# Transformer stack with sparse attention, gated MLP, forget-gate attention and retention

A Trainium2 kernel in Tile, and a series of changes to it. Each change is traced through the code, then its result is given.

The kernel runs 256 tokens of width 2048 through a chain of sublayers, with the fp32 operands of most products split into a high and a low float32r part. `unit` loads a weight piece into `raw` and splits it into `h` and `l`; `gemm_w` and `gemm_x` multiply these on PE into four `acc` slots of PSUM, and ScalarE and VectorE read the results out. Many large activations share eleven slots of the `acts` pool, temporaries live in a pool per phase or in `small`, and `tr` and `at` hold mostly transposes and attention products. Softer work such as attention heads is written as generators in `beside`, advanced by one `next` per queue at each `step()`, and `need` steps until named generators have finished. Semaphores follow from the traced reads and writes of each tile, slots are given at first writes in code order per tag, and other ready work may be reordered.

## The inputs

The reference program's inputs, by name, type and shape:

~~~text
x: float32 [1, 256, 2048]
attn_norm_g: float32 [2048]
w_in: float32 [2048, 5200]
pool_w: float32 [4, 256, 256]
pool_scale: float32 [1024]
q_norm_g: float32 [128]
k_norm_g: float32 [128]
w_out: float32 [2048, 2048]
ffn_norm_g: float32 [2048]
w_up: float32 [2048, 11264]
conv_w: float32 [3, 11264]
conv_b: float32 [11264]
w_down: float32 [5632, 2048]
fox_w_in_2: float32 [1, 2048, 8208]
fox_b_f_2: float32 [1, 16]
fox_q_gain_2: float32 [1, 128]
fox_k_gain_2: float32 [1, 128]
fox_w_out_2: float32 [1, 2048, 2048]
ret_w_in_2: float32 [1, 2048, 12288]
ret_w_out_2: float32 [1, 4096, 2048]
ln_gain_2: float32 [2, 2048]
ln_bias_2: float32 [2, 2048]
~~~

## The kernel

This version passes the check below.

~~~python
import math
from contextlib import ExitStack, contextmanager
from collections import deque
from functools import partial
import numpy as np
import concourse.bass as bass
import concourse.tile as tile
from concourse import mybir
from concourse._compat import with_exitstack
from concourse.masks import make_identity
F32 = mybir.dt.float32
FR = mybir.dt.float32r
I32 = mybir.dt.int32
AF = mybir.ActivationFunctionType
OP = mybir.AluOpType
AX = mybir.AxisListType
P = 128
D = 2048
S = 256
DFF = 5632
NJ = DFF // P
EPS = 1e-6
LN_EPS = 1e-5
ALPHA = (2.0 * 2) ** 0.25
WINDOWS = (2, 4, 8, 16)
TOPK = 64
MASKED = -3.0e38
MARK = -3.3e38
BIG = 1.0e30
UE = 1024
SLOTS = 11
V = {}
def _columns():
    at = 0
    for name, n in (
        ("g_attn", 16), ("g_ffn", 16), ("pool_s", 8),
        ("gq1", 1), ("gk1", 1), ("gq2", 1), ("gk2", 1),
        ("cw", 3 * 2 * NJ), ("cb", 2 * NJ), ("bf", 16),
    ):
        V[name] = (at, n)
        at += n
    return at
NV = _columns()
C = {}
def _constants():
    at = 0
    for name, n in (("tri", 128), ("cm", 128), ("pen", 128), ("rcnt", 64), ("cos", 256), ("sin", 256)):
        C[name] = (at, n)
        at += n
    return at
NC_ = _constants()
@with_exitstack
def block(ctx: ExitStack, tc: tile.TileContext, a, out):
    nc = tc.nc
    mm = nc.tensor.matmul
    act = nc.scalar.activation
    v_ = nc.vector
    const = ctx.enter_context(tc.tile_pool(name="const", bufs=1))
    hp = ctx.enter_context(tc.tile_pool(name="hid", bufs=6))
    ap_ = ctx.enter_context(tc.tile_pool(name="acts", bufs=SLOTS))
    wp = ctx.enter_context(tc.tile_pool(name="wts", bufs=1))
    sp = ctx.enter_context(tc.tile_pool(name="small", bufs=2))
    accp = ctx.enter_context(tc.tile_pool(name="acc", bufs=4, space=bass.MemoryType.PSUM))
    trp = ctx.enter_context(tc.tile_pool(name="tr", bufs=2, space=bass.MemoryType.PSUM))
    atp = ctx.enter_context(tc.tile_pool(name="at", bufs=2, space=bass.MemoryType.PSUM))
    n_ = [0]
    def nm(s):
        n_[0] += 1
        return f"{s}_{n_[0]}"
    temps = []
    @contextmanager
    def part():
        with tc.tile_pool(name=nm("part"), bufs=2, reuse_waits="tile") as pool:
            temps.append(pool)
            yield
        temps.pop()
    def H(shape=(P, 2048), dt=F32):
        return hp.tile(list(shape), dt, tag="A", name=nm("H"))
    def A(shape=(P, 2048), dt=F32):
        return ap_.tile(list(shape), dt, tag="A", name=nm("A"))
    def T(shape, tag, bufs=2, dt=F32):
        return temps[-1].tile(list(shape), dt, tag=tag, bufs=bufs, name=nm(tag))
    def sm(shape, tag, bufs=2, dt=F32):
        return sp.tile(list(shape), dt, tag=tag, bufs=bufs, name=nm(tag))
    def acc():
        return accp.tile([P, 512], F32, tag="acc", name=nm("acc"))
    def tr():
        return trp.tile([P, 512], F32, tag="tr", name=nm("tr"))
    def at_():
        return atp.tile([P, 512], F32, tag="at", name=nm("at"))
    vec = const.tile([P, NV], F32, name="vec")
    nc.scalar.dma_start(vec, a["vecs"])
    ident = const.tile([P, P], F32, name="ident")
    make_identity(nc, ident)
    cst = const.tile([P, NC_], F32, name="cst")
    nc.scalar.dma_start(cst, a["consts"])
    ones = const.tile([P, P], F32, name="ones")
    nc.gpsimd.memset(ones, 1.0)
    def vc(name, i=0, n=1):
        o = V[name][0] + i
        return vec[:, o:o + n]
    def cc(name):
        o, n = C[name]
        return cst[:, o:o + n]
    def unit(src, slot=False):
        n = src.shape[-1]
        raw = wp.tile([P, n], F32, tag="raw", bufs=3, name=nm("raw"))
        nc.sync.dma_start(raw, src)
        if slot:
            w = A((P, 2, n), FR)
            h, l = w[:, 0], w[:, 1]
        else:
            h = wp.tile([P, n], FR, tag="wh", bufs=4, name=nm("wh"))
            l = wp.tile([P, n], FR, tag="wl", bufs=4, name=nm("wl"))
        nc.scalar.copy(h, raw)
        v_.tensor_sub(l, raw, h.bitcast(F32))
        return h, l
    beside = (deque(), deque())
    done = set()
    def add(name, gen, line=1):
        def run():
            yield from gen
            done.add(name)
        beside[line].append(run())
    def step():
        for q in beside:
            if q and next(q[0], done) is done:
                q.popleft()
    def need(*names):
        while not done.issuperset(names):
            assert any(beside)
            step()
    waiting = []
    def run_waiting(n=0):
        while len(waiting) > n:
            waiting.pop(0)()
    def gemm_w(src, k0, kt, evac, chunks, lag=0, extra=False, before=None):
        nk = 4 * len(kt)
        ku = UE // 512
        nu = nk // ku
        def job(c, u, t, h, l, ps):
            if u == 0:
                ps[t] = acc()
            for i in range(ku):
                k = u * ku + i
                xh = kt[k // 4][:, k % 4, 0, t * P:(t + 1) * P]
                xl = kt[k // 4][:, k % 4, 1, t * P:(t + 1) * P]
                hs, ls = h[:, i * 512:(i + 1) * 512], l[:, i * 512:(i + 1) * 512]
                mm(ps[t], xh, hs, start=k == 0, stop=False)
                mm(ps[t], xh, ls, start=False, stop=False)
                mm(ps[t], xl, hs, start=False, stop=k == nk - 1)
            if u == nu - 1:
                evac(c, t, ps[t])
        for c in chunks:
            ps = [None, None]
            for u in range(nu):
                if before is not None:
                    before(c, u)
                h, l = unit(src[k0 + c * nu + u], extra and u % 2 == 1)
                job(c, u, 0, h, l, ps)
                waiting.append(partial(job, c, u, 1, h, l, ps))
                run_waiting(lag)
                step()
    def both(f):
        held = {}
        def g(c, t, ps):
            held.setdefault(c, []).append(ps)
            if t:
                f(c, held.pop(c))
        return g
    def gemm_x(src, b, kt):
        return gemm_xs(src, [b], kt)[0]
    def gemm_xs(src, blocks, kt, before=None):
        ps = [acc() for _ in blocks]
        ku = UE // P
        nu = 16 // ku
        for u in range(nu):
            if before is not None and u == nu // 2:
                before()
            for b, p in zip(blocks, ps):
                h, l = unit(src[b * nu + u])
                for i in range(ku):
                    k = u * ku + i
                    x = kt[k // 4][:, k % 4]
                    xx = x.rearrange("p a t -> p (a t)")
                    if k == 15:
                        mm(p[:, 0:S], l[:, i * P:(i + 1) * P], x[:, 0], start=False, stop=False)
                    mm(p, h[:, i * P:(i + 1) * P], xx, start=k == 0, stop=k == 15)
                    if k < 15:
                        mm(p[:, 0:S], l[:, i * P:(i + 1) * P], x[:, 0], start=False, stop=False)
                step()
        return ps
    def join(ps, out_):
        b = T((P, S), "half", 2)
        nc.scalar.copy(b, ps[:, S:2 * S])
        v_.tensor_add(out_, ps[:, 0:S], b)
    def rsqrt(v, shape, eps, scale=None):
        n = shape[1]
        w = sm(shape, f"rs_w{n}")
        v_.tensor_scalar(w, v, scale if scale is not None else 1.0, eps, op0=OP.mult, op1=OP.add)
        y = sm(shape, f"rs_y{n}", dt=I32)
        v_.tensor_scalar(y, w.bitcast(I32), 1, None, op0=OP.logical_shift_right)
        v_.tensor_scalar(y, y, -1.0, float(0x5F3759DF), op0=OP.mult, op1=OP.add)
        r = y.bitcast(F32)
        for i in range(3):
            q = sm(shape, f"rs_q{n}")
            v_.tensor_mul(q, r, r)
            v_.scalar_tensor_tensor(q, q, 0.5 if i < 2 else -0.5, w, op0=OP.mult, op1=OP.mult)
            z = sm(shape, f"rs_r{n}", bufs=4)
            v_.scalar_tensor_tensor(z, q, -1.5 if i < 2 else 1.5, r, op0=OP.add, op1=OP.mult)
            r = z
        return r
    def split(dst, k, n, src):
        s = src.rearrange("p (k t) -> p k t", k=n)
        h, l = dst[:, k:k + n, 0, :], dst[:, k:k + n, 1, :]
        nc.scalar.copy(h, s)
        v_.tensor_sub(l, s, h.bitcast(F32))
    def transposed(src_t, c, ps, j):
        for t in range(2):
            nc.tensor.transpose(ps[:, j * S + t * P:j * S + (t + 1) * P], src_t[t][:, c * P:(c + 1) * P], ident)
    def transposed_k(src, ps):
        for t in range(2):
            nc.tensor.transpose(ps[:, t * P:(t + 1) * P], src[:, t * P:(t + 1) * P], ident)
    def mm3(out_, xh, xl, wh, wl, first=True, last=True):
        mm(out_, xh, wh, start=first, stop=False)
        mm(out_, xh, wl, start=False, stop=False)
        mm(out_, xl, wh, start=False, stop=last)
    def KT():
        return A((P, 4, 2, S), FR)
    def HT():
        return H((P, 4, 2, S), FR)
    ph = ExitStack()
    ph.enter_context(part())
    xt = [H() for _ in range(2)]
    hT = [HT() for _ in range(4)]
    xT = {}
    def first(c, u):
        if u == 7:
            tokens()
        i, j = divmod(u, 4)
        if j == 0:
            xT[i] = A((P, 8, S))
        src = xT[i][:, 2 * j:2 * j + 2]
        nc.sync.dma_start(src, a["xT"][:, 2 * u:2 * u + 2, :])
        for j in range(2):
            k = 2 * u + j
            g = vc("g_attn", k)
            hk = hT[k // 4][:, k % 4]
            act(hk[:, 0, :], src[:, j], AF.Copy, scale=g)
            v_.scalar_tensor_tensor(hk[:, 1, :], src[:, j], g, hk[:, 0, :].bitcast(F32), op0=OP.mult, op1=OP.subtract)
    r1 = sm((P, 2), "r1", 1)
    rb = const.tile([P, S], F32, name="rb")
    def broadcast(r, dst):
        ps = tr()
        for t in range(2):
            nc.tensor.transpose(ps[:, t * P:(t + 1) * P], r[:, t:t + 1].to_broadcast([P, P]), ident)
        nc.scalar.copy(dst, ps[:, :S])
    def factors(ss, r):
        s2 = sm((P, 2), "ssum")
        v_.tensor_reduce(s2, ss, axis=AX.X, op=OP.add)
        v_.tensor_copy(r, rsqrt(s2, (P, 2), EPS, 1.0 / D))
        broadcast(r, rb)
    def tokens():
        ss = sm((P, 2, 4), "ss")
        for t in range(2):
            nc.sync.dma_start(xt[t], a["x"][t * P:(t + 1) * P, :])
        for t in range(2):
            for i in range(4):
                junk = T((P, 512), "ps", 2)
                act(junk, xt[t][:, i * 512:(i + 1) * 512], AF.Square, accum_out=ss[:, t, i:i + 1])
        factors(ss, r1)
    v1 = {}
    def ev_v1(c, t, ps):
        if t == 0:
            v1[c] = A((P, 2, 2, 512), FR)
        act(v1[c][:, 0, t], ps, AF.Copy, scale=r1[:, t:t + 1])
        v_.scalar_tensor_tensor(v1[c][:, 1, t], ps, r1[:, t:t + 1], v1[c][:, 0, t].bitcast(F32), op0=OP.mult, op1=OP.subtract)
    gemm_w(a["w_v1"], 0, hT, ev_v1, [0], before=first)
    kw = T((P, S), "pu", 2)
    join(gemm_x(a["w_ix"], 0, hT), kw)
    v_.tensor_mul(kw, kw, rb)
    khl = T((P, 2, S), "pdd", 1, dt=FR)
    kh, kl = khl[:, 0], khl[:, 1]
    for e in range(2):
        rows = slice(64 * e, 64 * e + 64)
        nc.scalar.copy(kh[rows], kw[0:64])
        v_.tensor_sub(kl[rows], kw[0:64], kh[0:64].bitcast(F32))
    wx = sm((P, 2, 16), "wx", 1)
    r2 = sm((P, 2), "r2", 1)
    v_.tensor_scalar(r2, r1, 1.0 / 32.0, None, op0=OP.mult)
    ps = tr()
    transposed_k(kw, ps)
    for t in range(2):
        act(wx[:, t], ps[:, t * P + 64:t * P + 80], AF.Copy, scale=r2[:, t:t + 1])
    pen = T((P, 384), "pen1", 1)
    isc = T((P, 384), "pd", 1)
    def index_scores(b, qs):
        yield
        for e in range(2):
            h = 2 * b + e
            rows = slice(64 * e, 64 * e + 64)
            p = at_()
            for o, t, n in ((0, 0, P), (P, 1, S)):
                ts = slice(t * P, (t + 1) * P)
                mm(p[:, o:o + n], qs[e][:, ts], kh[:, 0:n], start=True, stop=False)
                mm(p[:, o:o + n], qs[e][rows, ts], kl[rows, 0:n], start=False, stop=True)
            rel = T((P, 384), "sm", 2)
            act(rel, p[:, :384], AF.Relu)
            for t, cols in ((0, slice(0, P)), (1, slice(P, 384))):
                w = wx[:, t, h:h + 1]
                if h == 0:
                    v_.tensor_scalar(isc[:, cols], rel[:, cols], w, None, op0=OP.mult)
                else:
                    v_.scalar_tensor_tensor(isc[:, cols], rel[:, cols], w, isc[:, cols], op0=OP.mult, op1=OP.add)
    for b in range(8):
        qx = T((P, S), "yf", 2)
        join(gemm_x(a["w_qx"], b, hT), qx)
        qs = []
        for e in range(2):
            rows, others = slice(64 * e, 64 * e + 64), slice(64 - 64 * e, 128 - 64 * e)
            q = T((P, S), "pT", 2, dt=FR)
            nc.scalar.copy(q[rows], qx[rows])
            v_.tensor_sub(q[others], qx[rows], q[rows].bitcast(F32))
            qs.append(q)
        add(("index", b), index_scores(b, qs))
    def choose():
        mneg = T((P, P), "half", 2)
        v_.tensor_scalar(mneg, cc("cm"), -MASKED, MASKED, op0=OP.mult, op1=OP.add)
        for cols, diag in ((slice(0, P), slice(0, P)), (slice(P, 384), slice(S, 384))):
            v_.tensor_mul(isc[:, diag], isc[:, diag], cc("cm"))
            v_.tensor_add(isc[:, diag], isc[:, diag], mneg)
            cur = isc[:, cols]
            for r in range(TOPK // 8):
                m8 = sm((P, 8), "m8", 4)
                v_.max(m8, cur)
                n = cols.stop - cols.start
                nxt = T((P, n), "ps", 2)
                v_.match_replace(nxt, m8, cur, MARK)
                cur = nxt
                if r % 2:
                    yield
            v_.tensor_scalar(pen[:, cols], cur, MARK, None, op0=OP.is_equal)
            v_.tensor_mul(pen[:, diag], pen[:, diag], cc("cm"))
        v_.tensor_scalar(pen, pen, -BIG, BIG, op0=OP.mult, op1=OP.add)
    add("choose", choose())
    def normed_stats(ps, tmp):
        for t in range(2):
            act(tmp[:, t], ps[t], AF.Square)
        s2 = sm((P, 8), "s2")
        v_.tensor_reduce(s2, tmp[:, 0:2].rearrange("p a (h d) -> p (a h) d", d=P), axis=AX.X, op=OP.add)
        return s2
    def factors_of(s2, scale, rin):
        c, eps = (1.0, EPS * P) if scale else (1.0 / P, EPS)
        if rin is None:
            return rsqrt(s2, (P, 8), eps, c)
        f = sm((P, 2), "rin2")
        v_.tensor_mul(f, rin, rin)
        m = sm((P, 8), "s2m")
        for t in range(2):
            v_.tensor_scalar(m[:, 4 * t:4 * t + 4], s2[:, 4 * t:4 * t + 4], f[:, t:t + 1], None, op0=OP.mult)
        r = rsqrt(m, (P, 8), eps, c)
        o = sm((P, 8), "s2o", 4)
        for t in range(2):
            v_.tensor_scalar(o[:, 4 * t:4 * t + 4], r[:, 4 * t:4 * t + 4], rin[:, t:t + 1], None, op0=OP.mult)
        return o
    def heads(src, gain, dst):
        yield
        for hp in range(2):
            p = tr()
            for j in range(2):
                transposed([src[:, 0], src[:, 1]], 2 * hp + j, p, j)
            h = dst[:, 0, 2 * hp:2 * hp + 2, :].rearrange("p h t -> p (h t)")
            l = dst[:, 1, 2 * hp:2 * hp + 2, :].rearrange("p h t -> p (h t)")
            act(h, p, AF.Copy, scale=gain)
            v_.scalar_tensor_tensor(l, p, gain, h.bitcast(F32), op0=OP.mult, op1=OP.subtract)
            yield
    def heads_q(name, ps, gain, dst, rin=None):
        tmp = A((P, 4, 512))
        for t in range(2):
            nc.scalar.copy(tmp[:, 2 + t], ps[t])
        r = factors_of(normed_stats(ps, tmp), True, rin)
        add(name, heads(tmp[:, 2:4], gain, dst))
        return r
    def heads_k(name, ps, gain, dst, rin=None):
        tmp = A((P, 4, 512))
        r = factors_of(normed_stats(ps, tmp), False, rin)
        kn = tmp[:, 2:4]
        for t in range(2):
            v_.tensor_tensor(kn[:, t].rearrange("p (h d) -> p h d", d=P), ps[t].rearrange("p (h d) -> p h d", d=P),
                             r[:, 4 * t:4 * t + 4].unsqueeze(2).to_broadcast([P, 4, P]), op=OP.mult)
        add(name, heads(kn, gain, dst))
    def scores(q, k, rq, penalty):
        p = at_()
        mm3(p[:, 0:P], q[0][:, 0:P], q[1][:, 0:P], k[0][:, 0:P], k[1][:, 0:P])
        mm3(p[:, P:384], q[0][:, P:S], q[1][:, P:S], k[0], k[1])
        s = T((P, 384), "sm", 2)
        mx = sm((P, 2), "mx", 4)
        sums = sm((P, 2), "sums", 4)
        pr = T((P, 384), "pr", 2)
        for t, cols in ((0, slice(0, P)), (1, slice(P, 384))):
            v_.scalar_tensor_tensor(s[:, cols], p[:, cols], rq[t], penalty[:, cols], op0=OP.mult, op1=OP.subtract)
            v_.tensor_reduce(mx[:, t:t + 1], s[:, cols], axis=AX.X, op=OP.max, negate=True)
            act(pr[:, cols], s[:, cols], AF.Exp, bias=mx[:, t:t + 1], accum_out=sums[:, t:t + 1])
        rs = sm((P, 2), "rsum", 4)
        v_.reciprocal(rs, sums)
        for t, cols in ((0, slice(0, P)), (1, slice(P, 384))):
            v_.tensor_scalar(pr[:, cols], pr[:, cols], rs[:, t:t + 1], None, op0=OP.mult)
        return pr
    def turned(pr):
        p = at_()
        for j in range(3):
            nc.tensor.transpose(p[:, j * P:(j + 1) * P], pr[:, j * P:(j + 1) * P], ident)
        pT = T((P, 2, 384), "pT", 2, dt=FR)
        nc.scalar.copy(pT[:, 0], p[:, :384])
        v_.tensor_sub(pT[:, 1], p[:, :384], pT[:, 0].bitcast(F32))
        return pT
    def values(pT, vv):
        o = at_()
        mm3(o[:, 0:S], vv(0, 0), vv(1, 0), pT[:, 0, 0:S], pT[:, 1, 0:S], last=False)
        mm3(o[:, P:S], vv(0, 1), vv(1, 1), pT[:, 0, S:384], pT[:, 1, S:384], first=False)
        return o[:, 0:S]
    def attention(qk, rq, vv, penalty, after, needs):
        while not done.issuperset(needs):
            yield
        pr = {}
        for i in range(5):
            if i < 4:
                q, k = ([x[:, j, i] for j in range(2)] for x in qk)
                pr[i] = scores(q, k, [rq[:, 4 * t + i:4 * t + i + 1] for t in range(2)], penalty(i))
            yield
            if i:
                pT = turned(pr.pop(i - 1))
                yield
                after(i - 1, values(pT, lambda j, s: vv[:, j, s, (i - 1) * P:i * P]))
            else:
                yield
    yT = [None, None, None, None]
    qk1 = {}
    rq1 = {}
    def ev_q1(c, ps):
        qk1["q", c] = A((P, 2, 4, S), FR)
        rq1[c] = heads_q(("q1", c), ps, vc("gq1"), qk1["q", c], r1)
    def ev_k1(c, ps):
        qk1["k", c] = A((P, 2, 4, S), FR)
        heads_k(("k1", c), ps, vc("gk1"), qk1["k", c], r1)
    def attn1(c):
        yT[2 + c] = KT()
        add(("attn1", c), attention((qk1["q", c], qk1["k", c]), rq1[c], v1[c], lambda i: pen,
                                    lambda i, o: split(yT[2 + c], i, 1, o),
                                    ["choose", ("q1", c), ("k1", c)]), 0)
    gemm_w(a["w_v1"], 0, hT, ev_v1, [1])
    for c in range(2):
        gemm_w(a["w_k1"], 0, hT, both(ev_k1), [c])
        gemm_w(a["w_q1"], 0, hT, both(ev_q1), [c])
        attn1(c)
    pw = [unit(a["pool_w"][i], True) for i in range(2048 // UE)]
    def pool_lhs(part, g, kc, db):
        o = (g * 2 + kc) * 256 + db * P
        u, i = divmod(o, UE)
        return pw[u][part][:, i:i + P]
    def pool_in(g, w):
        u = T((P, 2, S), "pu", 2)
        for i in range(2):
            join(gemm_x(a["w_u"], 2 * g + i, hT), u[:, i])
            v_.tensor_mul(u[:, i], u[:, i], rb)
        cur, step = u, 1
        while step < w:
            nxt = T((P, 2, S), "ps", 2)
            v_.tensor_copy(nxt[:, :, 0:step], cur[:, :, 0:step])
            v_.tensor_add(nxt[:, :, step:], cur[:, :, step:], cur[:, :, 0:S - step])
            cur, step = nxt, 2 * step
        d = T((P, 2, S), "pd", 1)
        v_.scalar_tensor_tensor(d, cur, 1.0 / w, u, op0=OP.mult, op1=OP.subtract)
        rc = cc("rcnt")[:, 16 * g:16 * g + w].unsqueeze(1).to_broadcast([P, 2, w])
        v_.tensor_tensor(d[:, :, 0:w], cur[:, :, 0:w], rc, op=OP.mult)
        v_.tensor_sub(d[:, :, 0:w], d[:, :, 0:w], u[:, :, 0:w])
        dd = T((P, 2, 2, S), "pdd", 1, dt=FR)
        split(dd, 0, 2, d.rearrange("p a t -> p (a t)"))
        return dd
    def pool_out(g, dd):
        for db in range(2):
            ps = acc()
            for kc in range(2):
                if kc == 1:
                    mm(ps[:, 0:S], pool_lhs(1, g, kc, db), dd[:, kc, 0], start=False, stop=False)
                mm(ps, pool_lhs(0, g, kc, db), dd[:, kc].rearrange("p a t -> p (a t)"), start=kc == 0, stop=kc == 1)
                if kc == 0:
                    mm(ps[:, 0:S], pool_lhs(1, g, kc, db), dd[:, kc, 0], start=False, stop=False)
            f = vc("pool_s", 2 * g + db)
            b = T((P, S), "half", 2)
            act(b, ps[:, S:], AF.Copy, scale=f)
            y = T((P, S), "yf", 2)
            v_.scalar_tensor_tensor(y, ps[:, 0:S], f, b, op0=OP.mult, op1=OP.add)
            split(yT[g // 2], 2 * (g % 2) + db, 1, y)
    yT[1], yT[0] = KT(), KT()
    dd = None
    for g in (3, 2, 1, 0):
        nxt = pool_in(g, WINDOWS[g])
        if g < 3:
            pool_out(g + 1, dd)
        dd = nxt
    ss2 = sm((P, 2, 4), "ss")
    rf = sm((P, 2), "r1", 1)
    hT = [HT() for _ in range(4)]
    def ev_out1(c, t, ps):
        xs = xt[t][:, c * 512:(c + 1) * 512]
        v_.tensor_add(xs, ps, xs)
        junk = T((P, 512), "ps", 2)
        act(junk, xs, AF.Square, accum_out=ss2[:, t, c:c + 1])
        if t:
            add(("h", c), hidden(c))
    def hidden(c):
        yield
        for j in range(4):
            k = 4 * c + j
            if j % 2 == 0:
                p = tr()
            transposed(xt, k, p, j % 2)
            o = p[:, (j % 2) * S:(j % 2 + 1) * S]
            g = vc("g_ffn", k)
            act(hT[c][:, j, 0, :], o, AF.Copy, scale=g)
            v_.scalar_tensor_tensor(hT[c][:, j, 1, :], o, g, hT[c][:, j, 0, :].bitcast(F32), op0=OP.mult, op1=OP.subtract)
        if c == 3:
            yield
            factors(ss2, rf)
    def ready1(c, u):
        if c == 0 and u == 3:
            pool_out(0, dd)
        if c == 0 and u == 6:
            need(("attn1", 1))
    need(("attn1", 0))
    gemm_w(a["w_out"], 0, [yT[2], yT[1], yT[0], yT[3]], ev_out1, range(4), before=ready1)
    ph.close()
    ph.enter_context(part())
    gT = [KT() for _ in range(NJ // 4)]
    def conv(ps, f):
        u = T((P, S), "cu", 2)
        join(ps, u)
        v_.tensor_mul(u, u, rb)
        c = T((P, S), "cc", 4)
        w = [vc("cw", j * 2 * NJ + f) for j in range(3)]
        v_.tensor_scalar(c, u, w[2], vc("cb", f), op0=OP.mult, op1=OP.add)
        v_.scalar_tensor_tensor(c[:, 1:], u[:, :S - 1], w[1], c[:, 1:], op0=OP.mult, op1=OP.add)
        v_.scalar_tensor_tensor(c[:, 2:], u[:, :S - 2], w[0], c[:, 2:], op0=OP.mult, op1=OP.add)
        return c
    ps = gemm_xs(a["w_up"], [0, 1], hT, before=lambda: need(("h", 3)))
    for j in range(NJ):
        gate = conv(ps[0], j)
        sg = T((P, S), "yf", 2)
        act(sg, gate, AF.Silu)
        val = conv(ps[1] if j == 0 else gemm_x(a["w_up"], 2 * j + 1, hT), NJ + j)
        v_.tensor_mul(val, sg, val)
        split(gT[j // 4], j % 4, 1, val)
        if j + 1 < NJ:
            ps = [gemm_x(a["w_up"], 2 * j + 2, hT)]
    hT = [HT() for _ in range(4)]
    def ev_down(c, t, ps):
        xs = xt[t][:, c * 512:(c + 1) * 512]
        v_.tensor_add(xs, ps, xs)
        if t:
            add(("x", c), hidden2(c))
    def hidden2(c):
        yield
        for j in range(0, 4, 2):
            p = tr()
            for i in range(2):
                transposed(xt, 4 * c + j + i, p, i)
            split(hT[c], j, 2, p)
    gemm_w(a["w_down"], 0, gT, ev_down, range(4))
    ph.close()
    ph.enter_context(part())
    v2 = {}
    def ev_v2(c, t, ps):
        if t == 0:
            v2[c] = A((P, 2, 2, 512), FR)
        nc.scalar.copy(v2[c][:, 0, t], ps)
        v_.tensor_sub(v2[c][:, 1, t], ps, v2[c][:, 0, t].bitcast(F32))
    need(("x", 2))
    gemm_w(a["w_v2"], 0, hT, ev_v2, [0], before=lambda c, u: need(("x", 3)) if u == 6 else None)
    fT = T((P, S), "yf", 2)
    join(gemm_x(a["w_f"], 0, hT), fT)
    cs = sm((P, 2, 16), "cs", 1)
    def forget():
        yield
        ps = tr()
        transposed_k(fT, ps)
        zf = sm((P, 2, 16), "zf", 1)
        for t in range(2):
            v_.tensor_add(zf[:, t], ps[:, t * P:t * P + 16], vc("bf", 0, 16))
        z = zf.rearrange("p a b -> p (a b)")
        ab = sm((P, 32), "fa", 1)
        v_.scalar_tensor_tensor(ab, z, -1.0, z, op0=OP.mult, op1=OP.max)
        ex = sm((P, 32), "fe", 1)
        act(ex, ab, AF.Exp, scale=-1.0)
        s1 = sm((P, 32), "fs", 1)
        v_.tensor_scalar(s1, ex, 2.0, None, op0=OP.add)
        v_.reciprocal(s1, s1)
        v_.tensor_mul(s1, s1, ex)
        sq_ = sm((P, 32), "fq2", 1)
        v_.tensor_mul(sq_, s1, s1)
        pl = sm((P, 32), "fp", 1)
        v_.tensor_scalar(pl, sq_, 1.0 / 15.0, None, op0=OP.mult)
        for d in (13.0, 11.0, 9.0, 7.0, 5.0, 3.0):
            v_.scalar_tensor_tensor(pl, pl, 1.0 / d, sq_, op0=OP.add, op1=OP.mult)
        v_.scalar_tensor_tensor(pl, pl, 1.0, s1, op0=OP.add, op1=OP.mult)
        lf = sm((P, 2, 16), "lf", 1)
        v_.tensor_scalar(lf.rearrange("p a b -> p (a b)"), z, 0.0, None, op0=OP.min)
        v_.scalar_tensor_tensor(lf.rearrange("p a b -> p (a b)"), pl, -2.0, lf.rearrange("p a b -> p (a b)"), op0=OP.mult, op1=OP.add)
        yield
        p = tr()
        mm(p[:, 0:16], cc("tri"), lf[:, 0], start=True, stop=True)
        mm(p[:, 16:32], ones, lf[:, 0], start=True, stop=False)
        mm(p[:, 16:32], cc("tri"), lf[:, 1], start=False, stop=True)
        nc.scalar.copy(cs.rearrange("p a b -> p (a b)"), p[:, :32])
    add("forget", forget())
    qk2 = {}
    rq2 = {}
    def ev_q2(c, ps):
        qk2["q", c] = A((P, 2, 4, S), FR)
        rq2[c] = heads_q(("q2", c), ps, vc("gq2"), qk2["q", c])
    def ev_k2(c, ps):
        qk2["k", c] = A((P, 2, 4, S), FR)
        heads_k(("k2", c), ps, vc("gk2"), qk2["k", c])
    def penalty2(h):
        p = at_()
        for t in range(2):
            nc.tensor.transpose(p[:, t * P:(t + 1) * P], cs[:, t, h:h + 1].to_broadcast([P, P]), ident)
        pe = T((P, 384), "pe", 2)
        v_.scalar_tensor_tensor(pe[:, 0:P], p[:, 0:P], cs[:, 0, h:h + 1], cc("pen"), op0=OP.subtract, op1=OP.add)
        v_.tensor_scalar(pe[:, P:S], p[:, 0:P], cs[:, 1, h:h + 1], None, op0=OP.subtract)
        v_.scalar_tensor_tensor(pe[:, S:384], p[:, P:S], cs[:, 1, h:h + 1], cc("pen"), op0=OP.subtract, op1=OP.add)
        return pe
    oT = {}
    def attn2(c):
        oT[c] = T((P, 4, S), "o2", 2)
        add(("attn2", c), attention((qk2["q", c], qk2["k", c]), rq2[c], v2[c], lambda i: penalty2(4 * c + i),
                                    lambda i, o: nc.scalar.copy(oT[c][:, i], o),
                                    ["forget", ("q2", c), ("k2", c)]), 0)
    yT = [None] * 4
    def gate2(c):
        g4 = T((P, 4, S), "g4", 1)
        for i in range(4):
            join(gemm_x(a["w_g2"], 4 * c + i, hT), g4[:, i])
        act(g4, g4, AF.Silu)
        yT[c] = KT()
        def gated():
            while ("attn2", c) not in done:
                yield
            v_.tensor_mul(oT[c], oT[c], g4)
            for i in range(0, 4, 2):
                split(yT[c], i, 2, oT[c][:, i:i + 2].rearrange("p a t -> p (a t)"))
        add(("y2", c), gated())
    gemm_w(a["w_v2"], 0, hT, ev_v2, range(1, 4))
    for c in range(4):
        gemm_w(a["w_k2"], 0, hT, both(ev_k2), [c])
        gemm_w(a["w_q2"], 0, hT, both(ev_q2), [c])
        attn2(c)
        if c:
            gate2(c - 1)
    gate2(3)
    LAG = 7
    def ev_ln(stt, then):
        def f(c, t, ps):
            xs = xt[t][:, c * 512:(c + 1) * 512]
            v_.scalar_tensor_tensor(xs, xs, ALPHA, ps, op0=OP.mult, op1=OP.add)
            v_.bn_stats(stt[:, t, c], xs)
            if c == 3:
                mv = sm((P, 2), "mv")
                v_.bn_aggr(mv, stt[:, t])
                then(t, mv[:, 0:1], rsqrt(mv[:, 1:2], (P, 1), LN_EPS))
        return f
    hT = [HT() for _ in range(4)]
    def ln0(t, mu, r):
        ts = slice(t * P, (t + 1) * P)
        for c in range(4):
            cols = slice(c * 512, (c + 1) * 512)
            xs = xt[t][:, cols]
            v_.scalar_tensor_tensor(xs, xs, mu, gb0[:, cols], op0=OP.subtract, op1=OP.mult)
            v_.scalar_tensor_tensor(xs, xs, r, bb0[:, cols], op0=OP.mult, op1=OP.add)
            p = tr()
            for j in range(4):
                js = slice(j * P, (j + 1) * P)
                nc.tensor.transpose(p[:, js], xs[:, js], ident)
            p = p.rearrange("p (k t) -> p k t", k=4)
            nc.scalar.copy(hT[c][:, :, 0, ts], p)
            v_.tensor_sub(hT[c][:, :, 1, ts], p, hT[c][:, :, 0, ts].bitcast(F32))
    st = sm((P, 2, 4, 6), "st")
    ev = ev_ln(st, ln0)
    need(("y2", 2))
    gemm_w(a["w_out2"], 0, yT, ev, range(3), before=lambda c, u: need(("y2", 3)) if c == 0 and u == 6 else None)
    ph.close()
    ph.enter_context(part())
    gb0, bb0 = T((P, D), "gb0", 1), T((P, D), "bb0", 1)
    nc.scalar.dma_start(gb0, a["ln"][0:1, :].to_broadcast([P, D]))
    nc.scalar.dma_start(bb0, a["ln"][2:3, :].to_broadcast([P, D]))
    gemm_w(a["w_out2"], 0, yT, ev, [3], lag=LAG, extra=True)
    v3 = {}
    def ev_v3(c, t, ps):
        if t == 0:
            v3[c] = A((P, 2, 2, 512), FR)
        nc.scalar.copy(v3[c][:, 0, t], ps)
        v_.tensor_sub(v3[c][:, 1, t], ps, v3[c][:, 0, t].bitcast(F32))
    gemm_w(a["w_v3"], 0, hT, ev_v3, [0], lag=LAG, extra=True)
    gemm_w(a["w_v3"], 0, hT, ev_v3, range(1, 8))
    ph.close()
    ph.enter_context(part())
    def rotary(b):
        o = T((P, 2, S), "rot", 2)
        tt = T((P, 2, S), "rt", 2)
        for i in range(2):
            join(gemm_x(a["w_qk3"], b + i, hT), tt[:, i])
        m = T((P, S), "rm", 2)
        v_.tensor_mul(o[:, 0], tt[:, 0], cc("cos"))
        v_.tensor_mul(m, tt[:, 1], cc("sin"))
        v_.tensor_sub(o[:, 0], o[:, 0], m)
        m = T((P, S), "rm", 2)
        v_.tensor_mul(o[:, 1], tt[:, 0], cc("sin"))
        v_.tensor_mul(m, tt[:, 1], cc("cos"))
        v_.tensor_add(o[:, 1], o[:, 1], m)
        r = T((P, 2, 2, S), "rhl", 2, dt=FR)
        nc.scalar.copy(r[:, 0], o)
        v_.tensor_sub(r[:, 1], o, r[:, 0].bitcast(F32))
        return r
    yT = [None] * 8
    ys = {}
    def retain(h, q, k, dec):
        yield
        yield
        p = at_()
        for i in range(2):
            mm3(p[:, 0:S], k[:, 0, i, 0:P], k[:, 1, i, 0:P], q[:, 0, i], q[:, 1, i], first=i == 0, last=i == 1)
        for i in range(2):
            mm3(p[:, S:384], k[:, 0, i, P:S], k[:, 1, i, P:S], q[:, 0, i, P:S], q[:, 1, i, P:S], first=i == 0, last=i == 1)
        w = T((P, 384), "pw3", 1)
        v_.tensor_mul(w, p[:, :384], dec)
        pt = T((P, 2, 384), "pT3", 2, dt=FR)
        nc.scalar.copy(pt[:, 0], w)
        v_.tensor_sub(pt[:, 1], w, pt[:, 0].bitcast(F32))
        yield
        yield
        vh = v3[h]
        o = [at_(), at_()]
        mm3(o[0], pt[:, 0, 0:P], pt[:, 1, 0:P], vh[:, 0, 0], vh[:, 1, 0])
        mm3(o[1], pt[:, 0, P:S], pt[:, 1, P:S], vh[:, 0, 0], vh[:, 1, 0], last=False)
        mm3(o[1], pt[:, 0, S:384], pt[:, 1, S:384], vh[:, 0, 1], vh[:, 1, 1], first=False)
        mv = sm((P, 2, 2), "mv")
        s6 = sm((P, 2, 6), "s6")
        for t in range(2):
            v_.bn_stats(s6[:, t], o[t])
            v_.bn_aggr(mv[:, t], s6[:, t])
        vr = sm((P, 2), "vr")
        v_.tensor_copy(vr, mv[:, :, 1])
        r = rsqrt(vr, (P, 2), EPS)
        ys[h] = A((P, 4, 512))
        for t in range(2):
            v_.tensor_scalar(ys[h][:, t], o[t], mv[:, t, 0:1], r[:, t:t + 1], op0=OP.subtract, op1=OP.mult)
    def ev_g3(h, t, ps):
        if t == 0:
            need(("retain", h))
        y, sg = ys[h][:, t], ys[h][:, 2 + t]
        act(sg, ps, AF.Silu)
        v_.tensor_mul(y, y, sg)
        if t:
            yT[h] = KT()
            add(("y3", h), turn3(h))
    def turn3(h):
        y = ys.pop(h)
        yield
        for j in range(0, 4, 2):
            p = tr()
            for i in range(2):
                transposed([y[:, 0], y[:, 1]], j + i, p, i)
            split(yT[h], j, 2, p)
            yield
    for h in range(8):
        dec = T((P, 384), "dec", 2)
        nc.scalar.dma_start(dec, a["decay"][h])
        q = rotary(4 * h)
        k = rotary(4 * h + 2)
        add(("retain", h), retain(h, q, k, dec))
        gemm_w(a["w_g3"], 0, hT, ev_g3, [h])
    gb, bb = H(), H()
    nc.scalar.dma_start(gb, a["ln"][1:2, :].to_broadcast([P, D]))
    nc.scalar.dma_start(bb, a["ln"][3:4, :].to_broadcast([P, D]))
    def ln1(t, mu, r):
        for c in range(4):
            cols = slice(c * 512, (c + 1) * 512)
            xs = xt[t][:, cols]
            v_.scalar_tensor_tensor(xs, xs, mu, gb[:, cols], op0=OP.subtract, op1=OP.mult)
            v_.scalar_tensor_tensor(xs, xs, r, bb[:, cols], op0=OP.mult, op1=OP.add)
            nc.sync.dma_start(out[t * P:(t + 1) * P, cols], xs)
    st = sm((P, 2, 4, 6), "st")
    ev = ev_ln(st, ln1)
    need(("y3", 6))
    gemm_w(a["w_out3"], 0, yT, ev, range(3), before=lambda c, u: need(("y3", 7)) if c == 0 and u == 14 else None)
    gemm_w(a["w_out3"], 0, yT, ev, [3], lag=LAG, extra=True)
    run_waiting()
    ph.close()
def _w(w, ku=UE // 512):
    k, n = w.shape
    return np.ascontiguousarray(
        w.reshape(k // (P * ku), ku, P, n // 512, 512).transpose(3, 0, 2, 1, 4).reshape(-1, P, ku * 512)
    )
def _x(w, ku=UE // P):
    k, n = w.shape
    return np.ascontiguousarray(
        w.reshape(k // (P * ku), ku, P, n // P, P).transpose(3, 0, 2, 1, 4).reshape(-1, P, ku * P)
    )
def _pad(w):
    return np.concatenate([w, np.zeros((w.shape[0], P - w.shape[1]), w.dtype)], axis=1)
def _col(v):
    return v.reshape(-1, P).T
def _tables():
    f = np.float32
    i = np.arange(P)
    cst = np.zeros((P, NC_), f)
    def put(name, x):
        o, n = C[name]
        cst[:, o:o + n] = x
    put("tri", (i[:, None] <= i[None, :]).astype(f))
    put("cm", (i[None, :] <= i[:, None]).astype(f))
    put("pen", np.where(i[None, :] <= i[:, None], 0.0, BIG).astype(f))
    rc = np.ones((4, 16), f)
    for g, w in enumerate(WINDOWS):
        rc[g] = 1.0 / np.minimum(np.arange(16) + 1, w).astype(f)
    put("rcnt", np.broadcast_to(rc.reshape(1, 64), (P, 64)))
    inv = np.power(f(10000.0), -np.arange(0, 256, 2, dtype=f) / f(256.0)).astype(f)
    ang = (np.arange(S, dtype=f)[None, :] * inv[:, None]).astype(f)
    put("cos", np.cos(ang))
    put("sin", np.sin(ang))
    lg = np.log1p(-np.exp2(-5.0 - np.arange(8, dtype=np.float64)))
    t = np.arange(S)
    dt = t[None, :] - i[:, None]
    d0 = np.where(dt >= 0, np.exp(np.maximum(dt, 0)[None] * lg[:, None, None]), 0.0)
    dec = np.concatenate([d0, d0[:, :, :P]], axis=2) / 16.0
    return cst, dec.astype(f)
_OUT = ("out_dram", (S, D))
def kernel(**inputs):
    import concourse.bacc as _bacc
    import concourse.tile as _tile
    from concourse.bass_utils import run_bass_kernel_spmd as _run
    g = {k: np.asarray(v) for k, v in inputs.items()}
    w_in = g["w_in"]
    arrays = {"x": np.ascontiguousarray(g["x"].reshape(S, D))}
    arrays["xT"] = np.ascontiguousarray(arrays["x"].T.reshape(16, P, S).transpose(1, 0, 2))
    arrays["w_u"] = _x(w_in[:, 0:1024])
    arrays["w_q1"] = _w(w_in[:, 1024:2048])
    arrays["w_k1"] = _w(w_in[:, 2048:3072])
    arrays["w_v1"] = _w(w_in[:, 3072:4096])
    arrays["w_qx"] = _x(w_in[:, 4096:5120])
    arrays["w_ix"] = _x(_pad(w_in[:, 5120:5200]))
    pw = g["pool_w"].reshape(4, 2, P, 256).transpose(2, 0, 1, 3).reshape(P, 2048)
    arrays["pool_w"] = np.ascontiguousarray(pw.reshape(P, 2048 // UE, UE).transpose(1, 0, 2))
    w_out = g["w_out"]
    arrays["w_out"] = _w(np.concatenate([w_out[1024:1536], w_out[512:1024], w_out[:512], w_out[1536:]], axis=0))
    up = g["w_up"].reshape(D, 2, NJ, P).transpose(0, 2, 1, 3).reshape(D, 2 * DFF)
    arrays["w_up"] = _x(up)
    arrays["w_down"] = _w(g["w_down"])
    fox = g["fox_w_in_2"][0]
    arrays["w_q2"] = _w(fox[:, 0:2048])
    arrays["w_k2"] = _w(fox[:, 2048:4096])
    arrays["w_v2"] = _w(fox[:, 4096:6144])
    arrays["w_g2"] = _x(fox[:, 6144:8192])
    arrays["w_f"] = _x(_pad(fox[:, 8192:8208]))
    arrays["w_out2"] = _w(g["fox_w_out_2"][0])
    ret = g["ret_w_in_2"][0]
    qk = np.stack([ret[:, 0:2048].reshape(D, 8, 256), ret[:, 2048:4096].reshape(D, 8, 256)], axis=2)
    arrays["w_qk3"] = _x(qk.reshape(D, 4096))
    arrays["w_v3"] = _w(ret[:, 4096:8192])
    arrays["w_g3"] = _w(ret[:, 8192:12288])
    arrays["w_out3"] = _w(g["ret_w_out_2"][0])
    vec = np.zeros((P, NV), np.float32)
    def put(name, x):
        o, n = V[name]
        vec[:, o:o + n] = x
    put("g_attn", _col(g["attn_norm_g"]))
    put("g_ffn", _col(g["ffn_norm_g"]))
    put("pool_s", _col(g["pool_scale"]))
    put("gq1", g["q_norm_g"].reshape(P, 1))
    put("gk1", g["k_norm_g"].reshape(P, 1))
    put("gq2", g["fox_q_gain_2"].reshape(P, 1))
    put("gk2", g["fox_k_gain_2"].reshape(P, 1))
    put("cw", np.concatenate([_col(g["conv_w"][j]) for j in range(3)], axis=1))
    put("cb", _col(g["conv_b"]))
    put("bf", np.broadcast_to(g["fox_b_f_2"].reshape(1, 16), (P, 16)))
    arrays["vecs"] = vec
    arrays["ln"] = np.ascontiguousarray(np.concatenate([g["ln_gain_2"], g["ln_bias_2"]], axis=0))
    arrays["consts"], arrays["decay"] = _tables()
    nc = _bacc.Bacc("TRN2", target_bir_lowering=False, num_devices=1, dynamic_dma_scratch_size=1024)
    ins, feeds = {}, {}
    for name, x in arrays.items():
        feeds[f"in_{name}"] = x
        ins[name] = nc.dram_tensor(f"in_{name}", x.shape, F32, kind="ExternalInput").ap()
    out = nc.dram_tensor(_OUT[0], _OUT[1], F32, kind="ExternalOutput").ap()
    with _tile.TileContext(nc) as tc:
        block(tc, ins, out)
    r = _run(nc, [feeds], core_ids=[0])
    return r.results[0][_OUT[0]].reshape(1, S, D)
~~~

## The check

Each version is built for the chip and then run in the instruction-level simulator with its race detector on. The run must end, and the outputs must be finite and agree with the reference within bounds. A version can fail by a data race (a PSUM bank conflict among them), a semaphore race, a deadlock, NaN or inf, wrong values, a read of memory that it has not written, or a refusal by the build. The simulator fills memory that was never written with NaN and refuses most reads of bytes that still belong to an earlier tile. Tile gives a tile its slot at its first write; tiles of one tag take their slots in the order in which the code first writes them, while other ready work may be reordered; a deadlock over slots is found when the kernel is built.

## Change 1, to the kernel above

~~~diff
--- before.py
+++ after.py
@@ -235,13 +235,16 @@
     hT = [HT() for _ in range(4)]
     xT = {}
     def first(c, u):
-        if u == 7:
-            tokens()
+        if u == 6:
+            nc.scalar.dma_start(cst, a["consts"])
+            add("tokens", tokens())
         i, j = divmod(u, 4)
         if j == 0:
             xT[i] = A((P, 8, S))
         src = xT[i][:, 2 * j:2 * j + 2]
         nc.sync.dma_start(src, a["xT"][:, 2 * u:2 * u + 2, :])
+        if u == 0:
+            nc.scalar.dma_start(vec, a["vecs"])
         for j in range(2):
             k = 2 * u + j
             g = vc("g_attn", k)
@@ -262,17 +265,21 @@
         broadcast(r, rb)
     def tokens():
         ss = sm((P, 2, 4), "ss")
-        for t in range(2):
-            nc.sync.dma_start(xt[t], a["x"][t * P:(t + 1) * P, :])
-        for t in range(2):
-            for i in range(4):
+        for i in range(4):
+            for t in range(2):
+                cols = slice(i * 512, (i + 1) * 512)
+                nc.sync.dma_start(xt[t][:, cols], a["x"][t * P:(t + 1) * P, cols])
                 junk = T((P, 512), "ps", 2)
-                act(junk, xt[t][:, i * 512:(i + 1) * 512], AF.Square, accum_out=ss[:, t, i:i + 1])
+                act(junk, xt[t][:, cols], AF.Square, accum_out=ss[:, t, i:i + 1])
+                yield
         factors(ss, r1)
     v1 = {}
     def ev_v1(c, t, ps):
+        add(("v1", c, t), values1(c, t, ps))
+    def values1(c, t, ps):
         if t == 0:
             v1[c] = A((P, 2, 2, 512), FR)
+        yield
         act(v1[c][:, 0, t], ps, AF.Copy, scale=r1[:, t:t + 1])
         v_.scalar_tensor_tensor(v1[c][:, 1, t], ps, r1[:, t:t + 1], v1[c][:, 0, t].bitcast(F32), op0=OP.mult, op1=OP.subtract)
     gemm_w(a["w_v1"], 0, hT, ev_v1, [0], before=first)
@@ -892,7 +899,8 @@
         feeds[f"in_{name}"] = x
         ins[name] = nc.dram_tensor(f"in_{name}", x.shape, F32, kind="ExternalInput").ap()
     out = nc.dram_tensor(_OUT[0], _OUT[1], F32, kind="ExternalOutput").ap()
-    with _tile.TileContext(nc) as tc:
-        block(tc, ins, out)
+    with _tile.TileContext(nc, schedule_with_timeline_sim=True) as tc:
+        with tc.manual_schedule(engines={mybir.EngineType.PE}):
+            block(tc, ins, out)
     r = _run(nc, [feeds], core_ids=[0])
     return r.results[0][_OUT[0]].reshape(1, S, D)
~~~

The change runs `tokens` as a stepped generator loading `x` in column pieces, defers the `v1` evacuation into `values1`, reloads `vec` and `cst`, and fixes PE to program order. Two things are to be checked: whether `factors` has written `r1` and `rb` before the code for `kw` and `r2` reads them, and whether the `acc` tiles held for `values1` are released in an order PE can follow.

`tokens` has eight `yield`s, so `factors(ss, r1)` runs on the ninth `next`. Two steps of `w_v1` chunk 0 and two of `w_ix` make four before `v_.tensor_mul(kw, kw, rb)` and `r2` are traced, so these read `rb` and `r1` unwritten. That fault shows only in a run; a slot deadlock stops the build first. The two `acc` tiles held for `values1` are read by ScalarE and VectorE using `r1`, which is computed without PE, so they close no circle.

The last call, `gemm_w(a["w_out3"], 0, yT, ev, [3], lag=LAG, extra=True)`, decides. Eight `yT` tiles and odd units 1, 3 and 5 fill the eleven `acts` slots. Unit 7's `nc.scalar.copy(h, raw)` needs a twelfth.

With `LAG = 7`, PE's order is the `t` 0 jobs of units 0 to 7, then `t` 1 of unit 0, `t` 0 of unit 8, `t` 1 of unit 1. That last job frees unit 1 and `yT[0]`, but stands behind unit 7's job, which waits for `h`. Unit 8 likewise lacks a `wh`, and units 7, 8 and 9 fill `raw`.

Verdict: it deadlocks.

Result: the version deadlocked.

~~~text
DeadlockException: Deadlock detected!
Tile A_3954_20372 (needed by I-20373, InstTensorCopy from kernel.py::115) is waiting for a slot of tag 'A' of pool 'acts' (bufs=11); all of that tag's slots are held by A_3155_16271, A_3244_16716, A_3333_17161, A_3422_17606, A_3511_18051, A_3600_18496, A_3689_18941, A_3778_19386, A_3939_20303, A_3944_20326, A_3949_20349.
Tile raw_3961_20423 (needed by I-20424, InstDMACopy from kernel.py::108) is waiting for a slot of tag 'raw' of pool 'wts' (bufs=3); all of that tag's slots are held by raw_3953_20370, raw_3956_20388, raw_3959_20406.
Tile wh_3957_20390 (needed by I-20392, InstTensorCopy from kernel.py::115) is waiting for a slot of tag 'wh' of pool 'wts' (bufs=4); all of that tag's slots are held by wh_3935_20290, wh_3941_20314, wh_3946_20337, wh_3951_20360.
[cut]
~~~

## Change 2, to the kernel above

This one passes the check and is taken as given; a later change starts from it.

~~~diff
--- before.py
+++ after.py
@@ -1,7 +1,8 @@
 import math
-from contextlib import ExitStack, contextmanager
+from contextlib import ExitStack, contextmanager, nullcontext
 from collections import deque
 from functools import partial
+from itertools import cycle
 import numpy as np
 import concourse.bass as bass
 import concourse.tile as tile
@@ -60,6 +61,7 @@
     ap_ = ctx.enter_context(tc.tile_pool(name="acts", bufs=SLOTS))
     wp = ctx.enter_context(tc.tile_pool(name="wts", bufs=1))
     sp = ctx.enter_context(tc.tile_pool(name="small", bufs=2))
+    dp = ctx.enter_context(tc.tile_pool(name="dram", bufs=1, space=bass.MemoryType.DRAM))
     accp = ctx.enter_context(tc.tile_pool(name="acc", bufs=4, space=bass.MemoryType.PSUM))
     trp = ctx.enter_context(tc.tile_pool(name="tr", bufs=2, space=bass.MemoryType.PSUM))
     atp = ctx.enter_context(tc.tile_pool(name="at", bufs=2, space=bass.MemoryType.PSUM))
~~~

## Change 3, on top of change 2

~~~diff
--- before.py
+++ after.py
@@ -136,7 +136,7 @@
     def run_waiting(n=0):
         while len(waiting) > n:
             waiting.pop(0)()
-    def gemm_w(src, k0, kt, evac, chunks, lag=0, extra=False, before=None):
+    def gemm_w(src, k0, kt, evac, chunks, lag=0, extra=None, before=None, behind=None):
         nk = 4 * len(kt)
         ku = UE // 512
         nu = nk // ku
@@ -156,9 +156,10 @@
         for c in chunks:
             ps = [None, None]
             for u in range(nu):
+                with tc.issue_after(behind) if behind is not None and u > 1 else nullcontext():
+                    h, l = unit(src[k0 + c * nu + u], extra if u % 2 else None)
                 if before is not None:
                     before(c, u)
-                h, l = unit(src[k0 + c * nu + u], extra and u % 2 == 1)
                 job(c, u, 0, h, l, ps)
                 waiting.append(partial(job, c, u, 1, h, l, ps))
                 run_waiting(lag)
~~~

The change calls `unit` ahead of the `before` hook in `gemm_w`, adds an optional `behind` that wraps it in `issue_after`, and passes `extra` itself as the slot argument on odd `u`. Two things are to be checked: whether the `raw`, `wh` and `wl` slots claimed before the hook can be freed without the hook's work, and whether existing `extra` values select the same buffers in `unit`.

The calls with a `before` hook are `w_v1` chunk 0, `w_out`, `w_v2` chunk 0, and `range(3)` of `w_out2` and `w_out3`. None passes `lag`, so both jobs of a unit are traced before the next unit. The hooks load `xT`, write `hT`, run `tokens` or `pool_out(0, dd)`, or step queued generators through `need`. None of this calls `unit`: `pool_out` reads `pw`, loaded earlier. Hook work therefore takes no `raw`, `wh` or `wl` slot, while a unit's slots wait only on the splits and jobs of earlier units, which are traced, hooks included, before that unit. Every wait points backwards in the code.

Callers pass `extra=True` or nothing. On odd `u`, `True` enters `if slot:` and takes an `acts` tile; on even `u`, or with the default `None`, `wh` and `wl` are used. The calls with `extra=True` have no hook, so their order of units and jobs is unchanged. No caller passes `behind`, so `nullcontext()` is always entered. Each product reads the same buffers as in the version it starts from.

Verdict: it passes the check.

Result: the version passed the check.

## Change 4, to the kernel above

~~~diff
--- before.py
+++ after.py
@@ -892,7 +892,8 @@
         feeds[f"in_{name}"] = x
         ins[name] = nc.dram_tensor(f"in_{name}", x.shape, F32, kind="ExternalInput").ap()
     out = nc.dram_tensor(_OUT[0], _OUT[1], F32, kind="ExternalOutput").ap()
-    with _tile.TileContext(nc) as tc:
-        block(tc, ins, out)
+    with _tile.TileContext(nc, schedule_with_timeline_sim=True) as tc:
+        with tc.manual_schedule(engines={mybir.EngineType.PE}):
+            block(tc, ins, out)
     r = _run(nc, [feeds], core_ids=[0])
     return r.results[0][_OUT[0]].reshape(1, S, D)
~~~

The change turns on `schedule_with_timeline_sim` and traces `block` under `manual_schedule` for PE, so that PE instructions keep program order. Two things are to be checked: whether the `acc`, `tr` and `at` tiles can each get a slot without PE waiting on its own later instructions, and whether the lagged jobs in `waiting` free the `wh`, `wl` and `acts` slots that earlier-placed PE work needs.

A `gemm_w` chunk takes two of the four `acc` slots, and its `evac` readers run on ScalarE or VectorE. Each `tr` or `at` tile is read by those engines with no `yield` between taking it and reading it; `retain` reads `p` before taking two `o` tiles of the two `at` slots. No circle stands here.

In `gemm_w(a["w_out3"], 0, yT, ev, [3], lag=LAG, extra=True)` there are sixteen units. Eight `yT` tiles leave three of eleven `acts` slots, taken by units 1, 3 and 5; units 0, 2, 4 and 6 take all four `wh`. `run_waiting(lag)` pops unit 0's `t` 1 job only after unit 7's `t` 0 job, and unit 1's only after unit 8's `t` 0 job.

Unit 7's `nc.scalar.copy(h, raw)` needs a twelfth `acts` slot. Unit 1's tile and `yT[0]` are both released by unit 1's `t` 1 job, which PE's order puts behind unit 7's `t` 0 job, and that job waits for `h`. Unit 8's `wh` waits for unit 0's `t` 1 job, also behind. Units 7, 8 and 9 hold the three `raw` slots, so unit 10 stalls too.

Verdict: it deadlocks.

Result: the version deadlocked.

~~~text
DeadlockException: Deadlock detected!
Tile A_3954_20364 (needed by I-20365, InstTensorCopy from kernel.py::115) is waiting for a slot of tag 'A' of pool 'acts' (bufs=11); all of that tag's slots are held by A_3155_16263, A_3244_16708, A_3333_17153, A_3422_17598, A_3511_18043, A_3600_18488, A_3689_18933, A_3778_19378, A_3939_20295, A_3944_20318, A_3949_20341.
Tile raw_3961_20415 (needed by I-20416, InstDMACopy from kernel.py::108) is waiting for a slot of tag 'raw' of pool 'wts' (bufs=3); all of that tag's slots are held by raw_3953_20362, raw_3956_20380, raw_3959_20398.
Tile wh_3957_20382 (needed by I-20384, InstTensorCopy from kernel.py::115) is waiting for a slot of tag 'wh' of pool 'wts' (bufs=4); all of that tag's slots are held by wh_3935_20282, wh_3941_20306, wh_3946_20329, wh_3951_20352.
[cut]
~~~

## Change 5, to the kernel above

~~~diff
--- before.py
+++ after.py
@@ -271,11 +271,16 @@
         factors(ss, r1)
     v1 = {}
     def ev_v1(c, t, ps):
+        add(("v1", c, t), values1(c, t, ps))
+    def values1(c, t, ps):
         if t == 0:
             v1[c] = A((P, 2, 2, 512), FR)
+        yield
         act(v1[c][:, 0, t], ps, AF.Copy, scale=r1[:, t:t + 1])
         v_.scalar_tensor_tensor(v1[c][:, 1, t], ps, r1[:, t:t + 1], v1[c][:, 0, t].bitcast(F32), op0=OP.mult, op1=OP.subtract)
     gemm_w(a["w_v1"], 0, hT, ev_v1, [0], before=first)
+    gemm_w(a["w_v1"], 0, hT, ev_v1, [1])
+    need(("v1", 0, 1))
     kw = T((P, S), "pu", 2)
     join(gemm_x(a["w_ix"], 0, hT), kw)
     v_.tensor_mul(kw, kw, rb)
~~~

The change moves the `v1` evacuation into a queued generator `values1` and adds an early `gemm_w` for chunk 1 of `w_v1`, with the later call for that chunk kept. Two things are to be checked: whether the `ps` tiles held for `values1` leave enough of the four `acc` slots for the following products, and whether the `v1[1]` tile that `attn1(1)` takes is fully written before `values` reads it.

Chunk 0 leaves two `ps` tiles to two `values1` generators of two `next` calls each; the step after `u == 7` makes the first call. Chunk 1 takes the other two `acc` slots, four in all. Its steps after `u == 0` and `u == 2` trace the last reads of the held pair, on ScalarE and VectorE, with `r1` already written by the direct `tokens()` call. `need(("v1", 0, 1))` is then met. Chunk 1's pair is read out by the first steps of `w_ix` and of `w_qx`, while each `gemm_x` adds one tile.

At the kept call, one `index_scores` (two `next` calls) and `choose` (nine) are queued. Eight steps of that call and three of `w_k1` chunk 0 finish them. `values1` then binds a new `v1[1]` after `u == 3` and traces its writes after `u == 4` and `u == 6`; two held tiles and two for `w_k1` again make four. `attn1(1)` takes `v1[c]` only after `w_q1` chunk 1, so it reads the new, fully written tile. The older tile has no reader outside `values1` and is released after its writes.

Verdict: it passes the check.

Result: the version passed the check.

## Change 6, to the kernel above

~~~diff
--- before.py
+++ after.py
@@ -235,13 +235,16 @@
     hT = [HT() for _ in range(4)]
     xT = {}
     def first(c, u):
-        if u == 7:
-            tokens()
+        if u == 6:
+            nc.scalar.dma_start(cst, a["consts"])
+            add("tokens", tokens())
         i, j = divmod(u, 4)
         if j == 0:
             xT[i] = A((P, 8, S))
         src = xT[i][:, 2 * j:2 * j + 2]
         nc.sync.dma_start(src, a["xT"][:, 2 * u:2 * u + 2, :])
+        if u == 0:
+            nc.scalar.dma_start(vec, a["vecs"])
         for j in range(2):
             k = 2 * u + j
             g = vc("g_attn", k)
@@ -262,12 +265,13 @@
         broadcast(r, rb)
     def tokens():
         ss = sm((P, 2, 4), "ss")
-        for t in range(2):
-            nc.sync.dma_start(xt[t], a["x"][t * P:(t + 1) * P, :])
-        for t in range(2):
-            for i in range(4):
+        for i in range(4):
+            for t in range(2):
+                cols = slice(i * 512, (i + 1) * 512)
+                nc.sync.dma_start(xt[t][:, cols], a["x"][t * P:(t + 1) * P, cols])
                 junk = T((P, 512), "ps", 2)
-                act(junk, xt[t][:, i * 512:(i + 1) * 512], AF.Square, accum_out=ss[:, t, i:i + 1])
+                act(junk, xt[t][:, cols], AF.Square, accum_out=ss[:, t, i:i + 1])
+                yield
         factors(ss, r1)
     v1 = {}
     def ev_v1(c, t, ps):
~~~

The change makes `tokens` a generator queued at `u == 6` that loads and squares `x` in column pieces, and issues further loads of `vec` and `cst` inside `first`. Two things are to be checked: whether the second DMAs into `vec` and `cst` are ordered against the first loads and all readers, and whether `factors` has written `r1` and `rb` before `ev_v1` and the code for `kw` read them.

The second load of `vec` at `u == 0` is traced before the first `vc("g_attn", k)`, and that of `cst` at `u == 6` before any `cc` reader in `choose`. The sources are the same. The two loads of one tile are a tracked write-after-write pair, and later readers depend on the second, so semaphores order them. The Trainium skill's page "DMA: Bandwidth & Descriptors" names the completion semaphore as that order, not the queue. This place holds.

`tokens` has eight `yield`s, and `factors(ss, r1)` follows the last, so it runs on the ninth `next`. The step after `u == 6` makes the first. At `u == 7`, `job` calls `ev_v1`, whose `act(v1[c][:, 0, t], ps, AF.Copy, scale=r1[:, t:t + 1])` reads `r1`. One call of nine has been made and no write of `r1` stands before this read, so it waits for none, and the write from `factors` is ordered after it. The scale comes from bytes never written.

`rb` has the same fault: four calls precede `v_.tensor_mul(kw, kw, rb)`. That line stands after `ev_v1`, so `r1` is met first.

Verdict: it reads memory that it has not written, or goes out of bounds.

Result: the version read memory that it had not written, or went out of bounds.

~~~text
RuntimeError: Attempt to read data for sbuf tensor r1_8_99 (id: 16) accessed memory that's uninitialized
~~~
